# A change to a kernel

A Trainium2 kernel in raw Bass. Each change is traced through the code before it is run; then its result is given, and at the end why.

## The inputs

From the reference program:

~~~python
D_MODEL = 1024
BATCH = 1
SEQ = 128
DEPTH = 1
DEC_BATCH = 1
DEC_SEQ = 1024
PAST_LEN = 128
GRID_W = 64
D_MIX = D_MODEL
N_HEADS_A = 4
HEAD_DIM_A = 64
V_DIM_A = 2 * HEAD_DIM_A
D_ATTN = N_HEADS_A * V_DIM_A
D_RG = D_MIX - D_ATTN
RG_BLOCKS = 8
RG_BLOCK_W = D_RG // RG_BLOCKS
RG_C = 8.0
CONV_W = 4
CONV_PAD_LEFT = 2
D_FF = 2816
N_MOD = 9
D_IN = 3 * D_ATTN + 2 * D_RG
ROPE_BASE = 10000.0
QBLOCK = 128
EPS = 1e-6
kernel_name = 'hymba_diffattn_rglru_macaron_dit_step'
_drawn_inputs = setup_inputs
def setup_inputs(seed: int = 0) -> dict:
    key = jax.random.key(seed)
    ks = jax.random.split(key, 32)
    f32 = jnp.float32
    nrm = lambda kk, shape, s: jax.random.normal(kk, shape, f32) * s
    a0 = jax.random.uniform(ks[24], (DEPTH, 2, D_RG), f32, 0.9, 0.999)
    return {
        'x_prompt': nrm(ks[0], (BATCH, SEQ, D_MODEL), 1.0),
        'x_sample': nrm(ks[1], (DEC_BATCH, DEC_SEQ, D_MODEL), 1.0),
        'cache_attn_k': nrm(ks[2], (DEC_BATCH, DEPTH, PAST_LEN, N_HEADS_A, 2 * HEAD_DIM_A), 1.0),
        'cache_attn_v': nrm(ks[3], (DEC_BATCH, DEPTH, PAST_LEN, N_HEADS_A, V_DIM_A), 1.0),
        'state_rglru': nrm(ks[4], (DEC_BATCH, DEPTH, 2, D_RG), 0.5),
        'c': nrm(ks[5], (DEC_BATCH, D_MODEL), 1.0),
        'c_ctx': nrm(ks[6], (D_MODEL,), 1.0),
        'norm_g': 1.0 + nrm(ks[7], (DEPTH, 3, D_MODEL), 0.01),
        'w_mod': nrm(ks[8], (DEPTH, D_MODEL, N_MOD * D_MODEL), D_MODEL ** -0.5),
        'b_mod': nrm(ks[9], (DEPTH, N_MOD * D_MODEL), 0.01),
        'ffn_w_gate': nrm(ks[10], (DEPTH, 2, D_MODEL, D_FF), D_MODEL ** -0.5),
        'ffn_w_up': nrm(ks[11], (DEPTH, 2, D_MODEL, D_FF), D_MODEL ** -0.5),
        'ffn_w_down': nrm(ks[12], (DEPTH, 2, D_FF, D_MODEL), D_FF ** -0.5),
        'w_in': nrm(ks[13], (DEPTH, D_MODEL, D_IN), D_MODEL ** -0.5),
        'w_out': nrm(ks[14], (DEPTH, D_MIX, D_MODEL), D_MIX ** -0.5),
        'diff_lambda': nrm(ks[15], (DEPTH, 4, HEAD_DIM_A), 0.1),
        'subln_g': 1.0 + nrm(ks[16], (DEPTH, V_DIM_A), 0.01),
        'conv_w': nrm(ks[17], (DEPTH, CONV_W, D_RG), CONV_W ** -0.5),
        'conv_b': nrm(ks[18], (DEPTH, D_RG), 0.01),
        'rg_w_r': nrm(ks[19], (DEPTH, 2, RG_BLOCKS, RG_BLOCK_W, RG_BLOCK_W), RG_BLOCK_W ** -0.5),
        'rg_b_r': nrm(ks[20], (DEPTH, 2, D_RG), 0.01),
        'rg_w_i': nrm(ks[21], (DEPTH, 2, RG_BLOCKS, RG_BLOCK_W, RG_BLOCK_W), RG_BLOCK_W ** -0.5),
        'rg_b_i': nrm(ks[22], (DEPTH, 2, D_RG), 0.01),
        'rg_lambda': jnp.log(a0) - jnp.log1p(-a0),
        'final_g': 1.0 + nrm(ks[23], (D_MODEL,), 0.01),
    }
def setup_inputs(seed=0):
    import zlib
    import numpy as np
    out = dict(_drawn_inputs(seed))
    spreads = {}
    factors = {'cache_attn_k': 36.832,
     'cache_attn_v': 32.208,
     'state_rglru': 13.732,
     'norm_g': 5.923,
     'b_mod': 2.69,
     'subln_g': 200.0,
     'conv_b': 13.313,
     'rg_b_r': 48.387,
     'rg_b_i': 35.796,
     'final_g': 197.181}
    for name, (base, spread) in spreads.items():
        noise = np.random.default_rng([zlib.crc32(name.encode()), seed]).standard_normal(out[name].shape)
        drawn = base * np.exp(spread * noise) if base else spread * noise
        out[name] = __import__('jax').numpy.asarray(drawn.astype(out[name].dtype))
    for name, factor in factors.items():
        out[name] = (out[name] * factor).astype(out[name].dtype)
    return out
~~~

## The kernel

This version passes the check below. Parts that the changes do not touch are left out, as marked.

~~~python
import math
from contextlib import ExitStack
import numpy as np
import concourse.bass as bass
from concourse import mybir
F32 = mybir.dt.float32
F32R = mybir.dt.float32r
ACT = mybir.ActivationFunctionType
ALU = mybir.AluOpType
AX = mybir.AxisListType
P = 128
D = 1024
KT = D // P
CTX = 128
LAT = 1024
T = CTX + LAT
CH = 384
NC = T // CH
FF = 2816
FT = FF // P
NG = FT // 2
NH = 4
DH = 64
RGT = 4
NB_MOD = 18
# ... lines 26 to 31 stand in the diff
def chunk(c):
    return slice(c * CH, (c + 1) * CH)
def conds(c):
    if c == 0:
        return [(0, 0, CTX), (1, CTX, CH)]
    return [(1, c * CH, (c + 1) * CH)]
def build(nc, a, out):
    ctx = ExitStack()
    with ctx:
        def sem(name):
            return ctx.enter_context(nc.semaphore(name))
        def sb(name, shape, dt=F32, stack=ctx):
            return stack.enter_context(nc.sbuf_tensor("sb_" + name, shape, dt))
        ones = sb("ones", [P, P])
        mod = sb("mod", [P, 9 * KT, 2])
# ... lines 47 to 49 left out
        eps = sb("eps", [P, 1])
# ... lines 51 to 55 left out
        subg = sb("subg", [P, 1])
# ... lines 57 to 60 left out
        tmp = sb("tmp", [P, 4, CH])
        rstd = sb("rstd", [P, CH])
        acts = ExitStack()
        hH = sb("hH", [P, KT, T], F32R, acts)
        hL = sb("hL", [P, KT, T], F32R, acts)
        with ExitStack() as s:
            stage = sb("stage", [P, 2, 4, 1024], F32, s)
        with ExitStack() as s:
# ... lines 69 to 72 left out
            hidH = sb("hidH", [P, 2, T], F32R, s)
            hidL = sb("hidL", [P, 2, T], F32R, s)
            modp = sb("modp", [P, 512], F32, s)
            cs = sb("cs", [P, KT, 32], F32, s)
            cin = sb("cin", [P, KT, 2], F32, s)
            sel = sb("sel", [P, 2], F32, s)
# ... lines 79 to 101 stand in the diff
        acts.close()
        with ExitStack() as s:
            qH = sb("qH", [P, T], F32R, s)
            qL = sb("qL", [P, T], F32R, s)
            kH = sb("kH", [P, KEYS], F32R, s)
            kL = sb("kL", [P, KEYS], F32R, s)
            vHL = sb("vHL", [P, KEYS // P, 2, P], F32R, s)
# ... lines 109 to 115 stand in the diff
        cons = sem("cons")
        xin = [sem(f"xin{k}") for k in range(KT)]
        staged = [sem(f"staged{i}") for i in range(2)]
        raw_full = [sem(f"raw_full{s}") for s in range(SLOTS)]
# ... lines 120 to 146 left out
        m_ready = sem("m_ready")
        m_ev = sem("m_ev")
# ... lines 149 to 155 left out
        rg_m = sem("rg_m")
        rg_s = sem("rg_s")
        rg_y = sem("rg_y")
        acst = sem("acst")
# ... lines 160 to 167 stand in the diff
        mx_ready = sem("mx_ready")
        e_done = sem("e_done")
        pd_ready = sem("pd_ready")
        t_ready = sem("t_ready")
        t_hi = sem("t_hi")
        t_lo = sem("t_lo")
        o_ready = sem("o_ready")
        o_half = sem("o_half")
        o_done = sem("o_done")
        o_ss = sem("o_ss")
# ... lines 178 to 184 stand in the diff
        w_ready = sem("w_ready")
        w_x = sem("w_x")
        y_done = sem("y_done")
# ... lines 188 to 194 stand in the diff
        N_SMALL = 16 * len(SMALLS)
        N_ACST = 16 * 6
        FIRST = {"g0": 3, "u0": 4}
        F1 = {"m0": (0, 0), "m1": (1, 0), "m2": (2, 0), "m3": (3, 0), "g1": (4, 0),
              "u1": (0, 1), "d0": (1, 1), "d1": (2, 1), "g0": (3, 1), "u0": (4, 1)}
        F2 = {"g1": (0, 0), "u1": (1, 0), "d0": (2, 0), "d1": (0, 1), "g0": (1, 1), "u0": (2, 1)}
        used_f1 = [0, 0, 0, 1, 1]
        used_in = [2 * NG, 2 * NG, 2 * NG, 2 * NG, 2 * NG]
        used_wo = [used_in[0] + 8, used_in[1] + 8, used_in[2] + 2, used_in[3] + 2, used_in[4]]
        used_f2 = [used_wo[0] + 4, used_wo[1] + 4, used_wo[2]]
# ... lines 205 to 214 left out
        def alone(eng):
            eng.sem_inc(passed[eng is nc.vector], 1)
        @blk.sync
        def _(sp):
            def load_raw(slot, n, src):
                sp.wait_ge(raw_used[slot], n + 1)
                sp.dma_start(raw[:, slot], src).then_inc(raw_full[slot], 16)
# ... lines 222 to 232 left out
            for dst, name in SMALLS:
                sp.dma_start(dst, a[name]).then_inc(smalls, 16)
            for k in range(KT):
                sp.dma_start(x[:, k], a["x"][k]).then_inc(xin[k], 16)
            for b in range(PRE):
                if b >= 2:
                    sp.wait_ge(mod_prod, b - 1)
                sp.dma_start(stage[:, b % 2], a["w_mod"][b].rearrange("q p n -> p q n")).then_inc(staged[b % 2], 16)
# ... lines 241 to 245 left out
            load_raw(0, used_in[0], a["w_in"][0])
            load_raw(1, used_in[1], a["w_in"][1])
            sp.wait_ge(ffn[0]["x"], 3 + NG * NC * KT)
            for k in range(KT):
                sp.dma_start(xd[k], x[:, k]).then_inc(spilled, 16)
            sp.wait_ge(nrm[1]["h"], NC * KT)
            sp.dma_start(gw, a["gw"]).then_inc(gw_in, 16)
            for e in range(2, 8):
# ... lines 254 to 278 stand in the diff
                for f in range(2):
                    load_raw(f, i + (used_wo[f] + 1), a["w_out"][i * 2 + (2 + f)])
            load_raw(*first(1, "g0"), a["w_gate"][FT])
            load_raw(*first(1, "u0"), a["w_up"][FT])
            with sp.Fori(0, NG - 1) as i:
                ffn_loads(1, i, False)
            ffn_loads(1, NG - 1, True)
            for c in range(NC):
                for k in range(KT):
                    sp.wait_ge(y_done, c * KT + k + 1)
                    sp.dma_start(out["y"][k, :, chunk(c)], x[:, k, chunk(c)]).then_inc(y_out, 16)
            sp.wait_ge(y_out, 16 * NC * KT)
        @blk.tensor
        def _(pe):
            for z in range(2):
                pe.sem_inc(ffn[z]["u"], 6)
                pe.sem_inc(ffn[z]["d"], 24)
            def three(o, wH, wL, xH, xL, begin, end):
                pe.matmul(o, wH, xH, start=begin, stop=False)
                pe.matmul(o, wH, xL, start=False, stop=False)
                return pe.matmul(o, wL, xH, start=False, stop=end)
# ... lines 300 to 380 left out
            def in_tile(i, f, slot_n):
                pe.wait_ge(raw_used[f], slot_n + 2)
                for c in range(NC):
                    pe.wait_ge(nrm[1]["h"], (c + 1) * KT)
                    pe.wait_ge(m_ev, i * 6 + (f * NC + c + 1))
# ... lines 386 to 388 left out
                    m.then_inc(m_ready, 1)
            def gates(j):
                pe.wait_ge(xc_ready, j + 1)
                for n in range(12):
# ... lines 393 to 396 left out
                    for r in (slice(0, DH), slice(DH, P)):
                        m = pe.matmul(ps[r, 6 + n % 2, 0:CH], gw[r, w], x[r, 0, chunk(c)], start=True, stop=True,
                                      tile_position=(r.start, r.start))
# ... lines 400 to 407 left out
            pe.wait_ge(m_ev, 6 + 24)
            for hf in range(2):
                for kk in range(2):
                    pe.wait_ge(raw_used[2 + kk], used_in[2 + kk] + hf + 2)
                for t in range(T // P):
# ... lines 413 to 415 left out
                    tk = slice(t * P, (t + 1) * P)
                    for k in range(KT):
                        wv = slice((k % 4) * 256, (k % 4 + 1) * 256)
                        m = three(ps[:, n % 6, 0:256], hH[:, k, tk], hL[:, k, tk], wiH[:, k // 4, wv], wiL[:, k // 4, wv],
                                  k == 0, k == KT - 1)
                    m.then_inc(v_ready, 1)
            pe.wait_ge(v_ev, 18)
# ... lines 423 to 486 stand in the diff
            with pe.Fori(0, NG - 1) as i:
                ffn_pe(1, i)
            ffn_pe(1, NG - 1)
            pe.wait_ge(ffn[1]["x"], 3 + NG * 24)
            for c in range(NC):
                stats(3, c)
        @blk.scalar
        def _(act):
# ... lines 495 to 501 stand in the diff
                    act.wait_ge(*free)
                act.activation(dst, raw[:, slot], ACT.Copy).then_inc(w_hi, 1)
            def squares(z, c):
                s = nrm[z]
                for k in range(KT):
# ... lines 507 to 511 left out
                    act.activation(tmp[:, k % 2], x[:, k, chunk(c)], ACT.Square).then_inc(s["sq"], 1)
            def root(z, c):
# ... lines 514 to 517 left out
                act.activation(rstd[:], ps[:, 6, 0:CH], ACT.Sqrt, bias=eps[:, 0:1]).then_inc(s["sd"], 1)
            def h_hi(z, c):
                s = nrm[z]
                for k in range(KT):
                    act.wait_ge(s["hf"], c * KT + k + 1)
                    act.activation(hH[:, k, chunk(c)], tmp[:, 2 + k % 2], ACT.Copy).then_inc(s["hi"], 1)
# ... lines 524 to 533 left out
            def mod_evac(b, used):
                act.wait_ge(mod_prod, b + 1)
                if used:
                    act.sem_inc(raw_used[3], 1)
                act.activation(modp[:], ps[:, 7, :], ACT.Copy).then_inc(mod_copy, 1)
# ... lines 539 to 600 left out
            for e in range(4, 8):
                j = e - 4
                for c in range(NC):
                    act.wait_ge(m_ready, e * NC + c + 1)
                    act.activation(xg[:, j, chunk(c)], ps[:, (e % 2) * NC + c, 0:CH], ACT.Gelu_apprx_tanh).then_inc(m_ev, 1)
# ... lines 606 to 611 left out
                for n in range(12):
                    c, g = n % NC, n // NC
                    act.wait_ge(gate_ready, j * 12 + n + 1)
                    act.activation(x[:, 1 + g, chunk(c)], ps[:, 6 + n % 2, 0:CH], ACT.Sigmoid,
                                   bias=gbias[:, j, g // 2, g % 2:g % 2 + 1]).then_inc(gate_ev, 1)
                act.wait_ge(gate_ev, j * 12 + 12)
                for d in range(2):
                    act.activation(x[:, 5 + d], x[:, 1 + 2 * d], ACT.Exp, scale=glam[:, 0, 2 * j + d:2 * j + d + 1]).then_inc(rg_a, 1)
                act.wait_ge(rg_a, 2 * j + 2)
                for d in range(2):
                    act.activation(x[:, 1 + 2 * d], x[:, 1 + 2 * d], ACT.Tanh,
                                   scale=glam[:, 1, 2 * j + d:2 * j + d + 1]).then_inc(rg_e, 1)
                for d in range(2):
                    act.wait_ge(rg_m, 2 * j + d + 1)
                    act.activation(x[:, 1 + 2 * d], x[:, 1 + 2 * d], ACT.Sqrt).then_inc(rg_s, 1)
# ... lines 627 to 632 left out
            act.wait_ge(rg_y, RGT)
            def qk_pair(i, last):
                for f in range(2):
                    for c in range(NC):
                        act.wait_ge(m_ready, i * 6 + (24 + f * NC + c + 1))
                        alone(act)
                        act.activation(x[:, i * 2 + f, chunk(c)], ps[:, f * NC + c, 0:CH], ACT.Copy).then_inc(m_ev, 1)
                    if not last:
                        cast(wiH[:, f], f, i + (used_in[f] + 5))
            with act.Fori(0, 3) as i:
                qk_pair(i, False)
# ... lines 644 to 707 stand in the diff
            act.wait_ge(w_x, 6 + 24)
            norm(2)
            with act.Fori(0, NG - 1) as i:
                ffn_act(1, i, False)
# ... lines 712 to 715 left out
        def _(dve):
            chain = [0]
            def link(ins):
                chain[0] += 1
                ins.then_inc(step, 1)
                dve.wait_ge(step, chain[0])
            def lo(dst, slot, n, hi, count):
                dve.wait_ge(w_hi, count)
                dve.tensor_tensor(dst, raw[:, slot], hi.bitcast(F32), ALU.subtract).then_inc(raw_used[slot], 1)
            def flat(w):
                return w.rearrange("p k n -> p (k n)")
            for s in range(SLOTS):
                dve.sem_inc(raw_used[s], 1)
            for z in range(2):
                dve.sem_inc(ffn[z]["prod"], 2)
                dve.sem_inc(ffn[z]["x"], 3)
# ... lines 732 to 738 stand in the diff
            dve.memset(cs[:], 0.0).then_inc(cons, 1)
            dve.wait_ge(smalls, N_SMALL)
            g0, g1 = glam[:, 0], glam[:, 1]
            lt = hout[:].rearrange("p a b -> p (a b)")
            link(dve.tensor_scalar(lt, g0, -1.0, 0.0, ALU.mult, ALU.max))
            link(dve.tensor_scalar(g1, g0, -1.0, None, ALU.mult))
            link(dve.tensor_tensor(g1, g0, g1, ALU.min))
# ... lines 746 to 761 left out
            def mod_add(b):
                dve.wait_ge(mod_sum, b + 1)
                at = slice(4 * b, 4 * b + 4) if isinstance(b, int) else bass.ds(b * 4, 4)
                dve.tensor_tensor(mod[:, at], ps[:, 7, 0:8].rearrange("p (n c) -> p n c", c=2), bmod[:, at],
                                  ALU.add).then_inc(mod_done, 1)
# ... lines 767 to 811 left out
            def ffn_dve(z, i, last, w0):
# ... lines 813 to 827 left out
                def add(c):
# ... lines 829 to 856 left out
            whi_in = 2 + 6 * NG - 2
# ... lines 858 to 870 left out
            for j in range(RGT):
# ... lines 872 to 879 left out
                dve.sem_inc(xc_ready, 1)
# ... lines 881 to 887 left out
                for d in range(2):
                    dve.wait_ge(rg_e, 2 * j + d + 1)
                    link(dve.tensor_tensor(x[:, 7], x[:, 5 + d], x[:, 5 + d], ALU.mult))
                    dve.scalar_tensor_tensor(x[:, 1 + 2 * d], x[:, 7], 1.0, x[:, 1 + 2 * d], ALU.add,
                                             ALU.mult).then_inc(rg_m, 1)
# ... lines 893 to 903 left out
                link(dve.tensor_tensor(x[:, 1], x[:, 1], x[:, 3], ALU.add))
                dve.wait_ge(m_ev, 6 + 3 * (e + 1))
                dve.tensor_tensor(xr[:, j], x[:, 1], xg[:, j], ALU.mult).then_inc(rg_y, 1)
            for hf in range(2):
                for t in range(9):
                    n = hf * 9 + t
                    dve.wait_ge(v_ready, n + 1)
                    dve.tensor_copy(v[:, t, hf * 256:(hf + 1) * 256], ps[:, n % 6, 0:256]).then_inc(v_ev, 1)
                for kk in range(2):
                    if hf == 0:
# ... lines 914 to 1026 stand in the diff
                lo(flat(guL[:, 0, j]), slot, n, flat(guH[:, 0, j]), whi_f2 + j + 1)
            dve.wait_ge(w_x, 6 + 24)
            for c in range(NC):
                apply(2, c)
            with dve.Fori(0, NG - 1) as i:
# ... lines 1032 to 1034 left out
            for c in range(NC):
                dve.wait_ge(nrm[3]["sd"], c + 1)
                link(dve.reciprocal(rstd[:], rstd[:]))
                for k in range(KT):
                    xt = x[:, k, chunk(c)]
                    dve.scalar_tensor_tensor(xt, xt, fg[:, k:k + 1], rstd[:], ALU.mult, ALU.mult).then_inc(y_done, 1)
                dve.wait_ge(y_done, (c + 1) * KT)
                dve.sem_inc(nrm[3]["h"], KT)
# ... lines 1043 to 1057 left out
def kernel(x_prompt, x_sample, cache_attn_k, cache_attn_v, state_rglru, c, c_ctx, norm_g, w_mod, b_mod,
# ... lines 1059 to 1065 left out
    cos, sin = rope_tables()
# ... lines 1067 to 1112 left out
~~~

## The check

Each version is built for the chip and then run in the instruction-level simulator with its race detector on. The run must end, and the outputs must be finite and agree with the reference within bounds. A version can fail by a data race, a semaphore race, a deadlock, NaN or inf, wrong values, a read of memory that it has not written, or a refusal by the build. The simulator fills memory that was never written with NaN and refuses most reads of bytes that still belong to an earlier tile.

## Change 1, to the kernel above

~~~diff
--- before.py
+++ after.py
@@ -26,6 +26,10 @@
 PRE = NB_MOD - NG
 SLOTS = 5
 EPS = 1e-6
+KEY_TILES = [1] + [9] * 8
+GROUP0 = [0] + [1 + 3 * t for t in range(9)]
+GROUPS = GROUP0[9]
+MIX_ORDER = (4, 5, 6, 7, 0, 1, 2, 3)
 LAM_INIT = 0.8 - 0.6 * math.exp(0.0)
 KEYS = T + 128
 GRID_W = 64
@@ -79,23 +83,24 @@
         mid = ExitStack()
         v = sb("v", [P, T // P, 512], F32, mid)
         xr = sb("xr", [P, RGT, T], F32, mid)
-        xg = sb("xg", [P, RGT, T], F32, mid)
         with ExitStack() as s:
+            xg = sb("xg", [P, RGT, T], F32, s)
             wiH = sb("wiH", [P, 2, 1024], F32R, s)
             wiL = sb("wiL", [P, 2, 1024], F32R, s)
         with ExitStack() as s:
             cosT = sb("cosT", [P, LAT], F32, s)
             sinT = sb("sinT", [P, LAT], F32, s)
+            swp = sb("swp", [P, LAT], F32, s)
             vc = sb("vc", [P, 512], F32, s)
             kc = sb("kc", [P, NH, P], F32, s)
             ident = sb("ident", [P, P], F32, s)
+            dl = sb("dl", [P, 4, DH], F32, s)
             mx = sb("mx", [P, 2, 2], F32, s)
             nmx = sb("nmx", [P, 2, 2], F32, s)
-            sums = sb("sums", [P, 2, 2], F32, s)
-            rec = sb("rec", [P, 2, 2], F32, s)
-            coef = sb("coef", [P, 2], F32, s)
-            ss = sb("ss", [P, 16], F32, s)
-            dl = sb("dl", [P, 4, DH], F32, s)
+            sums = sb("sums", [P, 3, 2], F32, s)
+            rec = sb("rec", [P, 3, 2], F32, s)
+            coef = sb("coef", [P, 3], F32, s)
+            ss = sb("ss", [P, NH, 9], F32, s)
             lams = sb("lams", [P, 4], F32, s)
             nlam = sb("nlam", [P, 1], F32, s)
         mid.close()
@@ -109,7 +114,6 @@
             pr = sb("pr", [P, 2, 2, T], F32, s)
             pTH = sb("pTH", [P, 2, 9, P], F32R, s)
             pTL = sb("pTL", [P, 2, 9, P], F32R, s)
-            rot = sb("rot", [P, T], F32, s)
         xd = nc.dram_tensor("x_spilled", [KT, P, T], F32, kind="Internal").ap()
         ps = ctx.enter_context(nc.psum_tensor("ps", [P, 8, 512], F32))
         smalls = sem("smalls")
@@ -160,8 +164,7 @@
         outs = sem("outs")
         lam_p = sem("lam_p")
         lam_e = sem("lam_e")
-        pp_c = sem("pp_c")
-        pp_f = sem("pp_f")
+        roped = sem("roped")
         pp_hi = sem("pp_hi")
         pp_lo = sem("pp_lo")
         s_ready = sem("s_ready")
@@ -178,7 +181,6 @@
         o_sd = sem("o_sd")
         o_nrm = sem("o_nrm")
         ot_ready = sem("ot_ready")
-        ot_done = sem("ot_done")
         mix_hi = sem("mix_hi")
         mix_lo = sem("mix_lo")
         xback = sem("xback")
@@ -188,7 +190,6 @@
         passed = [sem(f'passed{e}') for e in range(2)]
         y_out = sem("y_out")
         gw = tmp[:].rearrange("p a b -> p (a b)")[:, 0:1024]
-        o9 = tmp[:].rearrange("p a b -> p (a b)")[:, 0:T]
         SMALLS = ((cin[:], "c"), (bmod[:], "bmod"), (ng[:], "ng"), (fg[:], "fg"), (convw[:], "convw"),
                   (convb[:], "convb"), (gbias[:], "gbias"), (glam[:, 0], "glam"), (h0[:], "h0"),
                   (subg[:], "subg"), (sel[:], "sel"))
@@ -254,25 +255,26 @@
                 load_raw(e % 2, used_in[e % 2] + e // 2, a["w_in"][e])
             for n in range(4):
                 load_raw(2 + n % 2, used_in[2 + n % 2] + n // 2, a["w_v"][n])
-            with sp.Fori(0, 4) as i:
-                for f in range(2):
-                    load_raw(f, i + (used_in[f] + 4), a["w_in"][i * 2 + (8 + f)])
+            load_raw(0, used_in[0] + 4, a["w_in"][8])
+            load_raw(1, used_in[1] + 4, a["w_in"][9])
             sp.wait_ge(rg_y, RGT)
             sp.dma_start(out["h"], hout[:]).then_inc(outs, 16)
+            for dst, name in ((cosT, "cos"), (sinT, "sin"), (vc, "vc"), (ident, "ident")):
+                sp.dma_start(dst[:], a[name]).then_inc(acst, 16)
+            sp.dma_start(kc[:], a["kc"].rearrange("h p t -> p h t")).then_inc(acst, 16)
+            sp.dma_start(dl[:].rearrange("p a b -> p (a b)"), a["dl"].partition_broadcast(P)).then_inc(acst, 16)
+            with sp.Fori(0, 3) as i:
+                for f in range(2):
+                    load_raw(f, i + (used_in[f] + 5), a["w_in"][i * 2 + (10 + f)])
             sp.wait_ge(v_ev, 18)
             sp.dma_start(out["v"], v[:, 0]).then_inc(outs, 16)
             sp.wait_ge(m_ev, 6 + 16 * NC)
             sp.dma_start(out["k"].rearrange("h p t -> p h t"), x[:, 4:8, 0:CTX]).then_inc(outs, 16)
-            sp.wait_ge(m_ready, 16 * NC)
-            for dst, name in ((cosT, "cos"), (sinT, "sin"), (vc, "vc"), (ident, "ident")):
-                sp.dma_start(dst[:], a[name]).then_inc(acst, 16)
-            sp.dma_start(kc[:], a["kc"].rearrange("h p t -> p h t")).then_inc(acst, 16)
-            sp.dma_start(dl[:].rearrange("p a b -> p (a b)"), a["dl"].partition_broadcast(P)).then_inc(acst, 16)
             load_raw(0, used_wo[0], a["w_out"][0])
             load_raw(1, used_wo[1], a["w_out"][1])
             sp.wait_ge(outs, 48)
             sp.wait_ge(spilled, 16 * KT)
-            sp.wait_ge(mix_lo, NC * KT)
+            sp.wait_ge(pp_lo, NH * 5)
             for k in range(KT):
                 sp.dma_start(x[:, k], xd[k]).then_inc(xback, 16)
             with sp.Fori(0, 3) as i:
@@ -423,64 +425,79 @@
             with pe.Fori(0, 4) as i:
                 for f in range(2):
                     in_tile(i + 4, f, i + (used_in[f] + 4))
-            def scores(q, k0, k1):
-                parts = [(c, min(CH, k1 - k0 - c * CH)) for c in range(-(-(k1 - k0) // CH))]
-                for c, w in parts:
+            def scores(q, m):
+                k0, k1 = (0, CTX) if q == 0 else (CTX, KEYS)
+                r = slice(m * DH, (m + 1) * DH)
+                for c in range(-(-(k1 - k0) // CH)):
+                    w = min(CH, k1 - k0 - c * CH)
                     kk = slice(k0 + c * CH, k0 + c * CH + w)
                     for j, (A, B) in enumerate(((qH, kH), (qH, kL), (qL, kH))):
-                        for m in range(2):
-                            r = slice(m * DH, (m + 1) * DH)
-                            mm = pe.matmul(ps[:, 3 * m + c, 0:w], A[r, q * P:(q + 1) * P], B[r, kk],
-                                           start=j == 0, stop=j == 2, tile_position=(m * DH, 0))
-                            if j == 2 and (c, w) == parts[-1]:
-                                mm.then_inc(s_ready, 1)
+                        mm = pe.matmul(ps[:, 3 * m + c, 0:w], A[r, q * P:(q + 1) * P], B[r, kk],
+                                       start=j == 0, stop=j == 2, tile_position=(m * DH, 0))
+                mm.then_inc(s_ready, 1)
+            def group(hd, t, g):
+                nk = KEY_TILES[t]
+                if 3 * g >= nk:
+                    return
+                if g == 0:
+                    pe.wait_ge(pd_ready, hd * 9 + (t + 1))
+                pe.wait_ge(t_lo, hd * GROUPS + (GROUP0[t] + g + 1))
+                for k in range(3 * g, min(3 * g + 3, nk)):
+                    m = pe.transpose(ps[:, 6, (k % 3) * P:(k % 3 + 1) * P], pr[:, t % 2, 0, k * P:(k + 1) * P],
+                                     ident[:])
+                m.then_inc(t_ready, 1)
+            def values(hd, t):
+                nk = KEY_TILES[t]
+                pe.wait_ge(t_lo, hd * GROUPS + (GROUP0[t + 1] + 1))
+                pe.wait_ge(o_done, hd * 9 + (t + 2))
+                for k in range(nk):
+                    rhs = vHL[:, 0 if t == 0 else 1 + k].rearrange("p a b -> p (a b)")
+                    pe.matmul(ps[:, 7, 0:256], pTH[:, t % 2, k], rhs, start=k == 0, stop=False)
+                    m = pe.matmul(ps[:, 7, 0:256], pTL[:, t % 2, k], rhs, start=False, stop=k == nk - 1)
+                m.then_inc(o_ready, 1)
             pe.wait_ge(m_ev, 6 + 48)
             pe.wait_ge(acst, N_ACST)
             with pe.Fori(0, NH) as hd:
-                pe.wait_ge(pp_lo, hd * 7 + 7)
-                for n in range(10):
-                    if n < 9:
-                        if n > 0:
-                            pe.wait_ge(e_done, hd * 18 + 2 * n)
-                        scores(n, *((0, CTX) if n == 0 else (CTX, KEYS)))
-                    if n == 0:
-                        continue
-                    t = n - 1
-                    nk = 1 if t == 0 else 9
-                    groups = 1 if t == 0 else 3
-                    g0 = 0 if t == 0 else 1 + 3 * (t - 1)
-                    pe.wait_ge(pd_ready, hd * 9 + (t + 1))
-                    if t == 0:
-                        pe.wait_ge(ot_done, hd * 3 + 1)
-                    for g in range(groups):
-                        pe.wait_ge(t_lo, hd * 25 + (g0 + g + 1))
-                        for k in range(3 * g, min(3 * g + 3, nk)):
-                            m = pe.transpose(ps[:, 6, (k % 3) * P:(k % 3 + 1) * P], pr[:, t % 2, 0, k * P:(k + 1) * P],
-                                             ident[:])
-                        m.then_inc(t_ready, 1)
-                    pe.wait_ge(t_lo, hd * 25 + (g0 + groups + 1))
-                    pe.wait_ge(o_done, hd * 9 + (t + 2))
-                    for k in range(nk):
-                        rhs = vHL[:, 0 if t == 0 else 1 + k].rearrange("p a b -> p (a b)")
-                        pe.matmul(ps[:, 7, 0:256], pTH[:, t % 2, k], rhs, start=k == 0, stop=False)
-                        m = pe.matmul(ps[:, 7, 0:256], pTL[:, t % 2, k], rhs, start=False, stop=k == nk - 1)
-                    m.then_inc(o_ready, 1)
-                pe.wait_ge(o_nrm, hd + 1)
-                for g in range(3):
-                    pe.wait_ge(ot_done, hd * 3 + (g + 1))
-                    for k in range(3):
-                        m = pe.transpose(ps[:, 6, k * P:(k + 1) * P], tmp[:, g, k * P:(k + 1) * P], ident[:])
-                    m.then_inc(ot_ready, 1)
-            pe.wait_ge(mix_lo, NC * KT)
-            with pe.Fori(0, 4) as i:
+                pe.wait_ge(pp_lo, hd * 5 + 3)
+                for n in range(11):
+                    for m in range(2):
+                        if n < 9:
+                            if n > 0:
+                                pe.wait_ge(e_done, hd * 18 + (2 * n + m - 1))
+                            scores(n, m)
+                        if 0 < n < 10:
+                            group(hd, n - 1, m)
+                    if n == 2:
+                        pe.wait_ge(pp_lo, hd * 5 + 5)
+                    if n > 1:
+                        values(hd, n - 2)
+                    if 0 < n < 10:
+                        group(hd, n - 1, 2)
+            def out_chunk(i, c):
                 for f in range(2):
                     pe.wait_ge(raw_used[f], i + (used_wo[f] + 2))
-                    for c in range(NC):
-                        pe.wait_ge(w_x, i * 6 + (f * NC + c + 1))
-                        for k in range(KT):
-                            m = three(ps[:, f * NC + c, 0:CH], wiH[:, f, k * P:(k + 1) * P], wiL[:, f, k * P:(k + 1) * P],
-                                      hH[:, k, chunk(c)], hL[:, k, chunk(c)], k == 0, k == KT - 1)
-                        m.then_inc(w_ready, 1)
+                    pe.wait_ge(w_x, i * 6 + (c * 2 + f + 1))
+                    for n, k in enumerate(MIX_ORDER):
+                        m = three(ps[:, f * NC + c, 0:CH], wiH[:, f, k * P:(k + 1) * P], wiL[:, f, k * P:(k + 1) * P],
+                                  hH[:, k, chunk(c)], hL[:, k, chunk(c)], n == 0, n == KT - 1)
+                    m.then_inc(w_ready, 1)
+            for c in range(NC):
+                for hd in range(NH):
+                    n = c * NH + hd
+                    pe.wait_ge(o_nrm, n + 1)
+                    if n >= 2:
+                        pe.wait_ge(mix_lo, (n - 2) // NH * KT + RGT + (n - 2) % NH + 1)
+                    for k in range(3):
+                        m = pe.transpose(ps[:, 6 + n % 2, k * P:(k + 1) * P], v[:, c * 3 + k, hd * P:(hd + 1) * P],
+                                         ident[:])
+                    m.then_inc(ot_ready, 1)
+                if c:
+                    out_chunk(0, c - 1)
+            pe.wait_ge(mix_lo, NC * KT)
+            out_chunk(0, NC - 1)
+            with pe.Fori(0, 3) as i:
+                for c in range(NC):
+                    out_chunk(i + 1, c)
             for c in range(NC):
                 stats(2, c)
             pe.wait_ge(w_x, 6 + 24)
@@ -495,7 +512,7 @@
             for z in range(2):
                 act.sem_inc(ffn[z]["silu"], 2)
             act.sem_inc(m_ev, 6)
-            act.sem_inc(ot_done, 1)
+            act.sem_inc(o_ss, 1)
             def cast(dst, slot, n, free=None):
                 act.wait_ge(raw_full[slot], n * 16 + 16)
                 if free is not None:
@@ -644,64 +661,68 @@
             qk_pair(3, True)
             act.wait_ge(m_ev, 6 + 48)
             act.wait_ge(m_ready, 48)
+            for e in range(2):
+                cast(wiH[:, e], e, used_wo[e])
             act.wait_ge(acst, N_ACST)
             act.wait_ge(lam_p, 1)
             act.activation(lams[:, 2:4], lams[:, 0:2], ACT.Exp).then_inc(lam_e, 1)
+            def p_hi(hd, t, g):
+                w = min(3, KEY_TILES[t] - 3 * g)
+                if w > 0:
+                    act.wait_ge(t_ready, hd * GROUPS + (GROUP0[t] + g + 1))
+                    act.activation(pTH[:, t % 2, 3 * g:3 * g + w].rearrange("p k n -> p (k n)"), ps[:, 6, 0:w * P],
+                                   ACT.Copy).then_inc(t_hi, 1)
+            def exps(hd, n, m):
+                act.wait_ge(mx_ready, hd * 18 + (2 * n + m + 1))
+                if n == 0:
+                    src, dst = ps[:, 3 * m, 0:CTX], pr[:, 0, m, 0:CTX]
+                else:
+                    src = ps[:, 3 * m:3 * m + 3, 0:CH]
+                    dst = pr[:, n % 2, m].rearrange("p (c t) -> p c t", c=NC)
+                act.activation(dst, src, ACT.Exp, bias=nmx[:, n % 2, m:m + 1],
+                               accum_out=sums[:, n % 3, m:m + 1]).then_inc(e_done, 1)
+            act.wait_ge(roped, KT)
             with act.Fori(0, NH) as hd:
-                act.activation(pr[:, 0, 0, 0:LAT], x[:, hd + 4, CTX:T], ACT.Copy).then_inc(pp_c, 1)
-                act.activation(pr[:, 0, 1, 0:LAT], x[:, hd, CTX:T], ACT.Copy).then_inc(pp_c, 1)
+                act.activation(kH[:, 0:T], x[:, hd + 4], ACT.Copy).then_inc(pp_hi, 1)
+                act.activation(kH[:, T:KEYS], kc[:, hd], ACT.Copy).then_inc(pp_hi, 1)
+                act.activation(qH[:], x[:, hd], ACT.Copy, scale=DH ** -0.5).then_inc(pp_hi, 1)
                 act.activation(vHL[:, 0:9, 0], v[:, :, bass.ds(hd * P, P)], ACT.Copy).then_inc(pp_hi, 1)
                 act.activation(vHL[:, 9, 0], vc[:, bass.ds(hd * P, P)], ACT.Copy).then_inc(pp_hi, 1)
-                act.activation(kH[:, 0:CTX], x[:, hd + 4, 0:CTX], ACT.Copy).then_inc(pp_hi, 1)
-                act.activation(kH[:, T:KEYS], kc[:, hd], ACT.Copy).then_inc(pp_hi, 1)
-                act.activation(qH[:, 0:CTX], x[:, hd, 0:CTX], ACT.Copy).then_inc(pp_hi, 1)
-                for j, dst in enumerate((kH, qH)):
-                    act.wait_ge(pp_f, hd * 2 + (j + 1))
-                    act.activation(dst[:, CTX:T], pr[:, 0, j, 0:LAT], ACT.Copy).then_inc(pp_hi, 1)
-                for n in range(10):
-                    if n < 9:
-                        act.wait_ge(mx_ready, hd * 9 + (n + 2))
-                        if n == 0:
-                            act.wait_ge(pp_lo, hd * 7 + 7)
-                        for m in range(2):
-                            if n == 0:
-                                src, dst = ps[:, 3 * m, 0:CTX], pr[:, 0, m, 0:CTX]
-                            else:
-                                src = ps[:, 3 * m:3 * m + 3, 0:CH]
-                                dst = pr[:, n % 2, m].rearrange("p (c t) -> p c t", c=NC)
-                            act.activation(dst, src, ACT.Exp, bias=nmx[:, n % 2, m:m + 1], scale=DH ** -0.5,
-                                           accum_out=sums[:, n % 2, m:m + 1]).then_inc(e_done, 1)
-                    if n == 0:
-                        continue
-                    t = n - 1
-                    nk = 1 if t == 0 else 9
-                    groups = 1 if t == 0 else 3
-                    g0 = 0 if t == 0 else 1 + 3 * (t - 1)
-                    for g in range(groups):
-                        act.wait_ge(t_ready, hd * 25 + (g0 + g + 1))
-                        w = min(3, nk - 3 * g)
-                        act.activation(pTH[:, t % 2, 3 * g:3 * g + w].rearrange("p k n -> p (k n)"), ps[:, 6, 0:w * P],
-                                       ACT.Copy).then_inc(t_hi, 1)
-                    act.wait_ge(o_ready, hd * 9 + (t + 1))
-                    act.activation(tmp[:, t // 3, (t % 3) * P:(t % 3 + 1) * P], ps[:, 7, 0:P], ACT.Copy,
-                                   scale=rec[:, t % 2, 0:1]).then_inc(o_half, 1)
-                act.wait_ge(o_ss, hd + 1)
-                act.activation(ss[:, 0:9], ss[:, 0:9], ACT.Sqrt, bias=eps[:, 0:1], scale=1.0 / P).then_inc(o_sd, 1)
-                for g in range(3):
-                    act.wait_ge(ot_ready, hd * 3 + (g + 1))
-                    alone(act)
-                    act.activation(x[:, hd, g * CH:(g + 1) * CH], ps[:, 6, 0:CH], ACT.Copy,
-                                   scale=subg[:, 0:1]).then_inc(ot_done, 1)
-            act.wait_ge(ot_done, 1 + 12)
-            for k in range(KT):
-                src = x[:, k] if k < 4 else xr[:, k - 4]
-                for c in range(NC):
-                    act.activation(hH[:, k, chunk(c)], src[:, chunk(c)], ACT.Copy).then_inc(mix_hi, 1)
-            for e in range(2):
-                cast(wiH[:, e], e, used_wo[e])
+                for n in range(12):
+                    for m in range(2):
+                        if 0 < n < 10:
+                            p_hi(hd, n - 1, m)
+                        if n < 9:
+                            exps(hd, n, m)
+                    if 2 <= n < 11:
+                        t = n - 2
+                        act.wait_ge(o_ready, hd * 9 + (t + 1))
+                        act.wait_ge(o_done, hd * 9 + (t + 1))
+                        act.activation(tmp[:, t % 2, 0:P], ps[:, 7, 0:P], ACT.Copy,
+                                       scale=rec[:, t % 3, 0:1]).then_inc(o_half, 1)
+                    if 0 < n < 10:
+                        p_hi(hd, n - 1, 2)
+                    if n >= 3:
+                        t = n - 3
+                        act.wait_ge(o_done, hd * 9 + (t + 3))
+                        act.wait_ge(o_ss, hd * 9 + (t + 1))
+                        alone(act)
+                        act.activation(tmp[:, 2, 0:P], v[:, t, bass.ds(hd * P, P)], ACT.Square,
+                                       accum_out=ss[:, hd, t:t + 1]).then_inc(o_ss, 1)
+            act.wait_ge(o_ss, 1 + NH * 9)
+            act.activation(ss[:], ss[:], ACT.Sqrt, bias=eps[:, 0:1], scale=1.0 / P).then_inc(o_sd, 1)
+            for c in range(NC):
+                for k in MIX_ORDER:
+                    if k < NH:
+                        n = c * NH + k
+                        act.wait_ge(ot_ready, n + 1)
+                        act.activation(hH[:, k, chunk(c)], ps[:, 6 + n % 2, 0:CH], ACT.Copy,
+                                       scale=subg[:, 0:1]).then_inc(mix_hi, 1)
+                    else:
+                        act.activation(hH[:, k, chunk(c)], xr[:, k - 4, chunk(c)], ACT.Copy).then_inc(mix_hi, 1)
             with act.Fori(0, 3) as i:
                 for f in range(2):
-                    cast(wiH[:, f], f, i + (used_wo[f] + 1), (w_ready, i * 6 + (3 * f + 3)))
+                    cast(wiH[:, f], f, i + (used_wo[f] + 1), (w_ready, i * 6 + (5 + f)))
             act.wait_ge(mix_lo, NC * KT)
             for j, w in enumerate(("g0", "u0")):
                 cast(guH[:, 0, j].rearrange("p k n -> p (k n)"), *first(1, w))
@@ -732,7 +753,6 @@
                 dve.sem_inc(ffn[z]["hidlo"], 2)
             dve.sem_inc(t_lo, 1)
             dve.sem_inc(o_done, 2)
-            dve.sem_inc(mx_ready, 1)
             dve.sem_inc(w_x, 6)
             dve.memset(ones[:], 1.0 / D).then_inc(cons, 1)
             dve.memset(eps[:], EPS).then_inc(cons, 1)
@@ -914,113 +934,122 @@
                         lo(wiL[:, kk], 2 + kk, None, wiH[:, kk], whi_in + 11 + kk)
                     else:
                         lo(wiL[:, kk], kk, None, wiH[:, kk], whi_in + 13 + kk)
-            with dve.Fori(0, 3) as i:
-                for f in range(2):
-                    lo(wiL[:, f], f, None, wiH[:, f], i * 2 + (whi_in + 15 + f))
             dve.wait_ge(acst, N_ACST)
             for j in range(2):
                 link(dve.tensor_tensor(dl[:, 2 * j], dl[:, 2 * j], dl[:, 2 * j + 1], ALU.mult))
                 link(dve.tensor_reduce(lams[:, j:j + 1], dl[:, 2 * j], AX.X, ALU.add))
             dve.sem_inc(lam_p, 1)
+            swap = [(p + 16) % 32 for p in range(32)]
+            for e in range(KT):
+                if e < 6:
+                    lo(wiL[:, e % 2], e % 2, None, wiH[:, e % 2], whi_in + 15 + e)
+                dve.wait_ge(m_ev, 6 + 24 + 3 * (e + 1))
+                xt = x[:, e, CTX:T]
+                link(dve.stream_shuffle(swp[:], xt, swap))
+                link(dve.tensor_tensor(xt, xt, cosT[:], ALU.mult))
+                link(dve.tensor_tensor(swp[:], swp[:], sinT[:], ALU.mult))
+                link(dve.tensor_tensor(xt, xt, swp[:], ALU.add))
+            dve.sem_inc(roped, KT)
+            whi_wo = whi_in + 20
+            for e in range(2):
+                lo(wiL[:, e], e, None, wiH[:, e], whi_wo + e + 1)
             dve.wait_ge(lam_e, 1)
             link(dve.tensor_tensor(nlam[:], lams[:, 3:4], lams[:, 2:3], ALU.subtract))
             link(dve.tensor_scalar(nlam[:], nlam[:], -LAM_INIT, None, ALU.add))
             chain0 = chain[0]
-            STEPS = 44
-            swap = [(p + 16) % 32 for p in range(32)]
-            dve.wait_ge(m_ev, 6 + 48)
+            STEPS = 36
             with dve.Fori(0, NH) as hd:
                 k_in = [0]
                 def hlink(ins):
                     k_in[0] += 1
                     ins.then_inc(step, 1)
                     dve.wait_ge(step, hd * STEPS + (chain0 + k_in[0]))
-                for j in range(2):
-                    dve.wait_ge(pp_c, hd * 2 + (j + 1))
-                    alone(dve)
-                    hlink(dve.stream_shuffle(pr[:, 1, j, 0:LAT], pr[:, 0, j, 0:LAT], swap))
-                    hlink(dve.tensor_tensor(pr[:, 0, j, 0:LAT], pr[:, 0, j, 0:LAT], cosT[:], ALU.mult))
-                    hlink(dve.tensor_tensor(pr[:, 1, j, 0:LAT], pr[:, 1, j, 0:LAT], sinT[:], ALU.mult))
-                    dve.tensor_tensor(pr[:, 0, j, 0:LAT], pr[:, 0, j, 0:LAT], pr[:, 1, j, 0:LAT],
-                                      ALU.add).then_inc(pp_f, 1)
-                dve.wait_ge(pp_f, hd * 2 + 2)
-                at = bass.ds(hd * P, P)
-                for j, (dst, src, hi) in enumerate((
-                        (vHL[:, 0:9, 1], v[:, :, at], vHL[:, 0:9, 0]), (vHL[:, 9, 1], vc[:, at], vHL[:, 9, 0]),
-                        (kL[:, 0:CTX], x[:, hd + 4, 0:CTX], kH[:, 0:CTX]), (kL[:, T:KEYS], kc[:, hd], kH[:, T:KEYS]),
-                        (qL[:, 0:CTX], x[:, hd, 0:CTX], qH[:, 0:CTX]),
-                        (kL[:, CTX:T], pr[:, 0, 0, 0:LAT], kH[:, CTX:T]), (qL[:, CTX:T], pr[:, 0, 1, 0:LAT], qH[:, CTX:T]))):
-                    dve.wait_ge(pp_hi, hd * 7 + (j + 1))
-                    dve.tensor_tensor(dst, src, hi.bitcast(F32), ALU.subtract).then_inc(pp_lo, 1)
-                for n in range(10):
-                    if n > 0:
-                        t = n - 1
-                        w = CTX if t == 0 else T
-                        dve.wait_ge(e_done, hd * 18 + (2 * t + 2))
-                        dve.wait_ge(o_done, hd * 9 + (t + 1))
-                        hlink(dve.reciprocal(rec[:, t % 2], sums[:, t % 2]))
-                        hlink(dve.scalar_tensor_tensor(coef[:, t % 2:t % 2 + 1], sums[:, t % 2, 0:1], nlam[:, 0:1],
-                                                       rec[:, t % 2, 1:2], ALU.mult, ALU.mult))
-                        dve.scalar_tensor_tensor(pr[:, t % 2, 0, 0:w], pr[:, t % 2, 1, 0:w], coef[:, t % 2:t % 2 + 1],
-                                                 pr[:, t % 2, 0, 0:w], ALU.mult, ALU.add).then_inc(pd_ready, 1)
-                    if n < 9:
-                        dve.wait_ge(mx_ready, hd * 9 + (n + 1))
-                        for m in range(2):
-                            dve.wait_ge(s_ready, hd * 18 + (2 * n + m + 1))
-                            src = ps[:, 3 * m, 0:CTX] if n == 0 else ps[:, 3 * m:3 * m + 3, 0:CH]
-                            ax = AX.X if n == 0 else AX.XY
-                            hlink(dve.tensor_reduce(mx[:, n % 2, m:m + 1], src, ax, ALU.max))
-                        dve.tensor_scalar(nmx[:, n % 2], mx[:, n % 2], -DH ** -0.5, None, ALU.mult).then_inc(mx_ready, 1)
-                    if n == 0:
-                        continue
-                    nk = 1 if t == 0 else 9
-                    g0_ = 0 if t == 0 else 1 + 3 * (t - 1)
-                    for g in range(1 if t == 0 else 3):
-                        dve.wait_ge(t_hi, hd * 25 + (g0_ + g + 1))
-                        w = min(3, nk - 3 * g)
+                def maxima(n, m):
+                    dve.wait_ge(s_ready, hd * 18 + (2 * n + m + 1))
+                    src = ps[:, 3 * m, 0:CTX] if n == 0 else ps[:, 3 * m:3 * m + 3, 0:CH]
+                    hlink(dve.tensor_reduce(mx[:, n % 2, m:m + 1], src, AX.X if n == 0 else AX.XY, ALU.max))
+                    dve.tensor_scalar(nmx[:, n % 2, m:m + 1], mx[:, n % 2, m:m + 1], -1.0, None,
+                                      ALU.mult).then_inc(mx_ready, 1)
+                def p_lo(t, g):
+                    w = min(3, KEY_TILES[t] - 3 * g)
+                    if w > 0:
+                        dve.wait_ge(t_hi, hd * GROUPS + (GROUP0[t] + g + 1))
                         at_k = slice(3 * g, 3 * g + w)
                         dve.tensor_tensor(flat(pTL[:, t % 2, at_k]), ps[:, 6, 0:w * P],
                                           flat(pTH[:, t % 2, at_k]).bitcast(F32), ALU.subtract).then_inc(t_lo, 1)
-                    o = tmp[:, t // 3, (t % 3) * P:(t % 3 + 1) * P]
-                    dve.wait_ge(o_half, hd * 9 + (t + 1))
-                    dve.scalar_tensor_tensor(o, ps[:, 7, P:2 * P], rec[:, t % 2, 0:1], o, ALU.mult,
-                                             ALU.add).then_inc(o_done, 1)
-                dve.wait_ge(o_done, hd * 9 + 11)
-                hlink(dve.tensor_tensor(rot[:], o9, o9, ALU.mult))
-                dve.tensor_reduce(ss[:, 0:9], rot[:].rearrange("p (t n) -> p t n", t=9), AX.X, ALU.add).then_inc(o_ss, 1)
-                dve.wait_ge(o_sd, hd + 1)
-                hlink(dve.reciprocal(ss[:, 0:9], ss[:, 0:9]))
-                for t in range(9):
-                    o = tmp[:, t // 3, (t % 3) * P:(t % 3 + 1) * P]
-                    m = dve.tensor_scalar(o, o, ss[:, t:t + 1], None, ALU.mult)
-                m.then_inc(o_nrm, 1)
-                assert k_in[0] == STEPS
+                def difference(t):
+                    w = CTX if t == 0 else T
+                    r = t % 3
+                    dve.wait_ge(e_done, hd * 18 + (2 * t + 2))
+                    hlink(dve.reciprocal(rec[:, r], sums[:, r]))
+                    hlink(dve.scalar_tensor_tensor(coef[:, r:r + 1], sums[:, r, 0:1], nlam[:, 0:1],
+                                                   rec[:, r, 1:2], ALU.mult, ALU.mult))
+                    dve.scalar_tensor_tensor(pr[:, t % 2, 0, 0:w], pr[:, t % 2, 1, 0:w], coef[:, r:r + 1],
+                                             pr[:, t % 2, 0, 0:w], ALU.mult, ALU.add).then_inc(pd_ready, 1)
+                at = bass.ds(hd * P, P)
+                for j, (dst, src, hi) in enumerate((
+                        (kL[:, 0:T], x[:, hd + 4], kH[:, 0:T]), (kL[:, T:KEYS], kc[:, hd], kH[:, T:KEYS]),
+                        (qL[:], x[:, hd], qH[:]),
+                        (vHL[:, 0:9, 1], v[:, :, at], vHL[:, 0:9, 0]), (vHL[:, 9, 1], vc[:, at], vHL[:, 9, 0]))):
+                    dve.wait_ge(pp_hi, hd * 5 + (j + 1))
+                    if j == 2:
+                        m = dve.scalar_tensor_tensor(dst, src, DH ** -0.5, hi.bitcast(F32), ALU.mult, ALU.subtract)
+                    else:
+                        m = dve.tensor_tensor(dst, src, hi.bitcast(F32), ALU.subtract)
+                    m.then_inc(pp_lo, 1)
+                for n in range(11):
+                    for m in range(2):
+                        if n < 9:
+                            maxima(n, m)
+                        if 0 < n < 10:
+                            p_lo(n - 1, m)
+                    if n < 9:
+                        difference(n)
+                    if n >= 2:
+                        t = n - 2
+                        dve.wait_ge(o_half, hd * 9 + (t + 1))
+                        dve.scalar_tensor_tensor(v[:, t, at], ps[:, 7, P:2 * P], rec[:, t % 3, 0:1], tmp[:, t % 2, 0:P],
+                                                 ALU.mult, ALU.add).then_inc(o_done, 1)
+                    if 0 < n < 10:
+                        p_lo(n - 1, 2)
+                assert k_in[0] == STEPS, k_in
             chain[0] += NH * STEPS
-            dve.wait_ge(ot_done, 1 + 12)
-            for k in range(KT):
-                src = x[:, k] if k < 4 else xr[:, k - 4]
+            dve.wait_ge(o_sd, 1)
+            link(dve.reciprocal(ss[:], ss[:]))
+            def sub_norm(c):
+                for hd in range(NH):
+                    for t in range(3 * c, 3 * c + 3):
+                        o = v[:, t, hd * P:(hd + 1) * P]
+                        m = dve.tensor_scalar(o, o, ss[:, hd, t:t + 1], None, ALU.mult)
+                    m.then_inc(o_nrm, 1)
+            sub_norm(0)
+            for c in range(NC):
+                for j, k in enumerate(MIX_ORDER):
+                    dve.wait_ge(mix_hi, c * KT + j + 1)
+                    hi = hH[:, k, chunk(c)].bitcast(F32)
+                    if k < NH:
+                        m = dve.scalar_tensor_tensor(hL[:, k, chunk(c)], ps[:, 6 + (c * NH + k) % 2, 0:CH], subg[:, 0:1], hi,
+                                                     ALU.mult, ALU.subtract)
+                    else:
+                        m = dve.tensor_tensor(hL[:, k, chunk(c)], xr[:, k - 4, chunk(c)], hi, ALU.subtract)
+                    m.then_inc(mix_lo, 1)
+                    if j == RGT - 1 and c + 1 < NC:
+                        sub_norm(c + 1)
+            def w_add(i):
                 for c in range(NC):
-                    dve.wait_ge(mix_hi, k * NC + c + 1)
-                    dve.tensor_tensor(hL[:, k, chunk(c)], src[:, chunk(c)], hH[:, k, chunk(c)].bitcast(F32),
-                                      ALU.subtract).then_inc(mix_lo, 1)
-            whi_wo = whi_in + 20
-            for e in range(2):
-                lo(wiL[:, e], e, None, wiH[:, e], whi_wo + e + 1)
-            def w_add(i, f):
-                for c in range(NC):
-                    dve.wait_ge(w_ready, i * 6 + (f * NC + c + 1))
-                    for cond, b, e in conds(c):
-                        xt = x[:, i * 2 + f, b:e]
-                        m = dve.scalar_tensor_tensor(xt, ps[:, f * NC + c, b - c * CH:e - c * CH],
-                                                     mod[:, i * 2 + (5 * KT + f), cond:cond + 1], xt, ALU.mult, ALU.add)
-                    m.then_inc(w_x, 1)
+                    for f in range(2):
+                        dve.wait_ge(w_ready, i * 6 + (2 * c + f + 1))
+                        for cond, b, e in conds(c):
+                            xt = x[:, i * 2 + f, b:e]
+                            m = dve.scalar_tensor_tensor(xt, ps[:, f * NC + c, b - c * CH:e - c * CH],
+                                                         mod[:, i * 2 + (5 * KT + f), cond:cond + 1], xt, ALU.mult, ALU.add)
+                        m.then_inc(w_x, 1)
             dve.wait_ge(xback, 16 * KT)
             with dve.Fori(0, 3) as i:
+                w_add(i)
                 for f in range(2):
-                    w_add(i, f)
                     lo(wiL[:, f], f, None, wiH[:, f], i * 2 + (whi_wo + 3 + f))
-            for f in range(2):
-                w_add(3, f)
+            w_add(3)
             whi_f2 = whi_wo + 8
             for j, w in enumerate(("g0", "u0")):
                 slot, n = first(1, w)
~~~

### Trace

1. Hunks in order.
- Constants: KEY_TILES, GROUP0, GROUPS, MIX_ORDER.
- Buffers: xg moves from `mid` into the wiH/wiL scope. swp is new, sums/rec/coef get three slots, ss becomes [P, NH, 9], and rot and o9 go.
- Semaphores: `roped` replaces pp_c/pp_f, and ot_done goes.
- SP: acst loads move up behind rg_y, the w_out loads no longer follow a wait on m_ready, and the x reload waits on pp_lo.
- PE: scores per m, group/values one and two tiles behind, and transposes of v into banks 6 and 7, interleaved with out_chunk in banks 0-5.
- ACT: o_ss starts at 1, w_out casts come early, q is scaled in the copy, and per-tile Square feeds ss.
- DVE: RoPE in x, mx_ready counts per m, the attention output is written into v, sub_norm works on v, and w_add is chunk-major.

2. Does the second scope still fit under xg while wiH lives on? xg takes 4*1152*4 = 18432 bytes. cosT, sinT and swp take 12288, vc and kc 4096, ident 512, dl 1024, and the small ones 16+16+24+24+12+144+16+4 = 256, which makes 18176. That is below 18432, so wiH/wiL stay clear with no padding, or with 32-byte padding (18304). The allocator's rounding is not printed.

3. Are xg's bytes free when cosT lands? The last read of xg is `dve.tensor_tensor(xr[:, j], x[:, 1], xg[:, j], ALU.mult).then_inc(rg_y, 1)`. SP does `sp.wait_ge(rg_y, RGT)` before the acst DMAs, and DVE waits on acst before it writes swp. Ordered.

4. Weight counts for w_in 8 to 15. Loads 8 and 9 go in at used_in+4, and 10+f at i+used_in+5. DVE's lo for e=0 waits whi_in+15, for e=5 whi_in+20, and w_out waits whi_wo+1 = whi_in+21. ACT's casts run in that order. At e=2 the load of w_in 12 needs slot 0 freed by lo at e=0, which has been done by then. No cycle.

5. RoPE: e=0 waits m_ev 33 and e=7 waits 54, which are ACT's copies into x[:, e]. Each step is linked. ACT does `act.wait_ge(roped, KT)` before reading x. The k DMA reads only columns 0:CTX of x[:, 4:8], disjoint from CTX:T. Closed.

6. Group counts. GROUP0 = [0,1,4,...,25], so GROUPS = 25. Tile 0 has one group: w = min(3, 1-3) is negative for g=1, and PE returns likewise. For t=8, g=2 the index is 24 and t_lo must reach hd*25+25, with one initial increment. All three engines count alike.

7. Score banks 3m to 3m+2. scores(n, m) waits e_done hd*18+2n+m-1, which is exps(n-1, m). For n=1, m=0 that is 1, and for n=8, m=1 it is 16. DVE's read precedes ACT's through mx_ready. Bank 6 passes PE, ACT, DVE by t_ready, t_hi, t_lo, and bank 7 by o_ready, o_half, o_done. No shared bank is open to two engines at once.

8. Deadlock? At n=2 PE issues scores(2,0), group(1,0), scores(2,1), group(1,1), values(0), group(1,2). ACT does p_hi(1,0), exps(2,0), p_hi(1,1), exps(2,1), the tile 0 evacuation, p_hi(1,2). DVE does maxima(2,0), p_lo(1,0), maxima(2,1), p_lo(1,1), difference(2), the combination for tile 0, p_lo(1,2). Each wait is met by an earlier item. At n=10 only values(8) and its evacuation remain; at n=11, the Square of tile 8. It ends.

9. rec and sums with three slots: difference(t+3) rewrites rec[t%3] after DVE's combination of tile t at iteration t+2, with hlinks in between on one FIFO queue. ACT's read of rec came before o_half. sums[t%3] is rewritten by ACT only after mx_ready of tile t+3, behind the linked reads. pr[t%2] is refilled at t+2 after p_hi took all of t's t_ready counts. Fine.

10. v is now a destination. The new line is `dve.scalar_tensor_tensor(v[:, t, at], ps[:, 7, P:2 * P], ...).then_inc(o_done, 1)`. With hd=0, t=0 it writes v[:, 0, 0:128]. Who else reads those bytes? ACT's and DVE's copies into vHL come earlier through pp_hi and pp_lo. PE reads v only after o_nrm. A further reader is SP: `sp.dma_start(out["v"], v[:, 0]).then_inc(outs, 16)`, issued after v_ev 18, which reads all 512 columns of tile 0. In the version before, attention output went to tmp and v was not written after v_ev in the lines shown.

11. Is that DMA's completion ordered before the DVE write? Its only signal is outs. The printed wait is `sp.wait_ge(outs, 48)`, on SP, before the x reload. Besides its own step waits, DVE's waits on the way to the write are acst, m_ev, w_hi, lam_e, pp_hi, s_ready, e_done, t_hi and o_half, and none includes outs. The w_hi count for w_out implies that SP issued its w_out loads, hence that it had already issued the v DMA, but issue is not completion. The Trainium skill's DMA page says DMAs from one engine do not complete in FIFO order and that only the full semaphore count shows a transfer is done. So raw_full of the later w_out load proves nothing for v. ACT and PE in the printed attention code do not wait on outs either.

12. Does SP's later progress feed back? After outs 48 comes `sp.wait_ge(pp_lo, NH * 5)` and then xback, which DVE awaits only in the w_out phase, long after the write at hd=0, t=0. No path. The read of v[:, 0] and the write of v[:, 0, 0:128] are unordered, and likewise the other heads' writes to tile 0.

13. Remaining places. x reload against ACT's and DVE's reads: pp_lo 20 covers both. hH/hL over q, k, p: ACT has passed o_ready of the last tile and o_ss 37, and DVE follows mix_hi. Transposes into bank 6+n%2 wait mix_lo of n-2, e.g. n=4 waits 0*8+4+2+1 = 7, DVE's read for n=2. out_chunk and w_add agree on c*2+f+1, and the casts wait w_ready 5+f. Sound.

14. Weighing: the single fault found is the output DMA of v[:, 0] against DVE's new writes into v. It holds on every schedule as a missing order, and the race detector should report it. In time the DMA would probably finish first, so values would likely come out right; that leaves some doubt. The forecast is a data race on v.

Verdict before the run: it fails with a data race (chance of passing: 10 in 100).

### Result

The version passed the check.

## Why change 1 passed

A near version deadlocked:

~~~text
DeadlockException: Deadlock detected!
simulate(): machine quiescent with 9 timeline(s) still parked — deadlock:
  Core 0: SP waits for DVE, DVE waits for SP.
  The program has branches, so an instruction said to be still to come may never run.
  Core 0: SP is stuck at I-9044 (FusedRegOps, just before kernel.py:222): raw_used0 (Sem117) is 28 and must be >= 29. DVE I-7715 (TensorTensor, kernel.py:743) would add 1, but comes 5 instructions after I-7705, where DVE is stuck; 8 more instructions would add to it.
[cut]
~~~

From that version to this one:

~~~diff
--- before.py
+++ after.py
@@ -256,7 +256,6 @@
             for n in range(4):
                 load_raw(2 + n % 2, used_in[2 + n % 2] + n // 2, a["w_v"][n])
-            with sp.Fori(0, 4) as i:
-                for f in range(2):
-                    load_raw(f, i + (used_in[f] + 4), a["w_in"][i * 2 + (8 + f)])
+            load_raw(0, used_in[0] + 4, a["w_in"][8])
+            load_raw(1, used_in[1] + 4, a["w_in"][9])
             sp.wait_ge(rg_y, RGT)
             sp.dma_start(out["h"], hout[:]).then_inc(outs, 16)
@@ -265,4 +264,7 @@
             sp.dma_start(kc[:], a["kc"].rearrange("h p t -> p h t")).then_inc(acst, 16)
             sp.dma_start(dl[:].rearrange("p a b -> p (a b)"), a["dl"].partition_broadcast(P)).then_inc(acst, 16)
+            with sp.Fori(0, 3) as i:
+                for f in range(2):
+                    load_raw(f, i + (used_in[f] + 5), a["w_in"][i * 2 + (10 + f)])
             sp.wait_ge(v_ev, 18)
             sp.dma_start(out["v"], v[:, 0]).then_inc(outs, 16)
~~~

The easiest place to break is SP's queue. DVE does `dve.wait_ge(acst, N_ACST)` before its first `lo` of the loop over `e`, and that `lo` frees slot 0.

In the near version all eight q/k loads stood ahead of the acst DMAs. With `used_in` = 22, the load of `w_in` 12 is n = 28 and needs raw_used0 >= 29. The consumption of `w_in` 8 brings it to 28; the 29th increment is the `lo` of `w_in` 10, at e = 0. The message shows exactly 28 against 29. DVE is stuck five instructions before a TensorTensor that would add 1, and the message says that it waits for SP. Ahead of that `lo` the printed code holds the acst wait, four linked lambda instructions and a `sem_inc`, and acst is the only wait on SP among them. Here only `w_in` 8 and 9 are loaded first; `with sp.Fori(0, 3) as i:` follows the acst DMAs.

The blamed `out["v"]` read is ordered too. DVE runs `lo(wiL[:, e], e, None, wiH[:, e], whi_wo + e + 1)` before attention. That needs ACT's `w_out` cast, which needs `raw_full` from a load issued after the v DMA. The skill's DMA page says an engine's semaphore write lands after all its earlier writes; a full 16 from a load on all 16 engines therefore covers it. That both DMAs span 16 is likely; their DRAM shapes are not printed.

On a chip. No chip run of this version is shown, and a pass in the simulator leaves that open.

The trace in hindsight. Step 11 went wrong: "So raw_full of the later w_out load proves nothing for v." It took the page's warning, whose case is a later DMA on one engine after one on 16, as covering every pair. `load_raw` fills `raw[:, slot]`, by the 128-partition layout likely a 16-engine DMA, and its increments land behind the earlier writes of each engine. DVE's `w_out` `lo` waits stand before `with dve.Fori(0, NH) as hd:`, so the chain reaches the write to `v`. Step 12's "No path" and step 14's missing order "on every schedule" fall with it.

Step 4 reached the right loads and its counts hold, but "No cycle" was closed without setting the acst wait against SP's issue order. The printed order of SP's acst DMAs and second load loop, beside DVE's acst wait, was the line to quote. Step 8's "only values(8) and its evacuation remain" at n=10 is also short: `if n >= 3:` gives ACT the Square of tile 7 there, which changes nothing about deadlock.

To carry over. When loads through a reused slot and constant loads share one DMA queue, find the consumer's first wait on the constants and check that no load ahead of them needs a slot freed after that wait. Before calling an output DMA unordered, see whether a full-count wait on a later DMA of the same queue, over the same 16 engines, already covers it.
